# A change to a kernel

A Trainium2 kernel in raw Bass. Each change is traced through the code before it is run; then its result is given, and at the end why.

## The inputs

From the reference program:

~~~python
D_MODEL = 1024
BATCH = 1
SEQ = 128
DEPTH = 2
DEC_BATCH = 1
DEC_SEQ = 256
PAST_LEN = 128
GRID_W = 64
N_EVEN = (DEPTH + 1) // 2
N_ODD = DEPTH // 2
H_RET = 4
RET_DK = 128
RET_DV = 128
RET_W = H_RET * RET_DV
RET_CHUNK = 128
H_DIFF = 4
DIFF_QK = 64
DIFF_V = 128
DIFF_W = H_DIFF * DIFF_V
Q_BLOCK = 128
ROPE_BASE = 10000.0
HY_BANDS = 16
HY_EMB = 1 + 2 * HY_BANDS
HY_FH = 64
HY_DECAY_TARGET = 1e-2
HY_FAST = 0.3
HY_SLOW = 1.5
HY_SHIFT = 0.05
N_EXPERTS = 16
N_GROUPS = 4
TOP_K = 2
D_FF_EXPERT = 512
ALPHA = (2 * DEPTH) ** 0.25
BETA = (8 * DEPTH) ** -0.25
LN_EPS = 1e-5
kernel_name = 'hybrid_retention_diffattn_hyena_moe_diffusion_step'
~~~

The reference program's inputs, by name, type and shape:

~~~text
x_prompt: float32 [1, 128, 1024]
x_sample: float32 [1, 256, 1024]
cache_diff_k: float32 [1, 1, 128, 4, 128]
cache_diff_v: float32 [1, 1, 128, 4, 128]
state_ret_fwd: float32 [1, 1, 4, 128, 128]
state_ret_bwd: float32 [1, 1, 4, 128, 128]
c: float32 [1, 1024]
c_ctx: float32 [1024]
ada_w: float32 [2, 1024, 6144]
ada_b: float32 [2, 6144]
ln_w: float32 [2, 2, 1024]
ln_b: float32 [2, 2, 1024]
ev_w_in: float32 [1, 1024, 3584]
ev_w_out: float32 [1, 1024, 1024]
ret_decay_fwd: float32 [1, 4]
ret_decay_bwd: float32 [1, 4]
ret_gn_w: float32 [1, 512]
diff_lambda: float32 [1, 4, 64]
diff_subln_w: float32 [1, 128]
hy_w_in: float32 [1, 1024, 3072]
hy_conv_w: float32 [1, 3, 3072]
hy_conv_b: float32 [1, 3072]
hy_ffn_w1: float32 [1, 33, 64]
hy_ffn_b1: float32 [1, 64]
hy_ffn_w2: float32 [1, 64, 64]
hy_ffn_b2: float32 [1, 64]
hy_ffn_w3: float32 [1, 64, 2048]
hy_freq: float32 [1, 64]
hy_filter_bias: float32 [1, 1024]
hy_w_out: float32 [1, 1024, 1024]
router_w: float32 [1024, 16]
router_bias: float32 [16]
moe_w_gate: float32 [2, 16, 1024, 512]
moe_w_up: float32 [2, 16, 1024, 512]
moe_w_down: float32 [2, 16, 512, 1024]
~~~

## The kernel

This version passes the check below. Parts that the changes do not touch are left out, as marked.

~~~python
import math
from contextlib import ExitStack
import concourse.bass as bass
from concourse import mybir
import numpy as np
F32 = mybir.dt.float32
I32 = mybir.dt.int32
ACT = mybir.ActivationFunctionType
ALU = mybir.AluOpType
AX = mybir.AxisListType.X
P = 128
D = 1024
KT = D // P
NT = 3
T = NT * P
# ... lines 16 to 18 left out
NE = 16
NG = 4
FT = 4
BLK = 32
HALF = 256
MAX_BLOCKS = NE + 2 * T // BLK
# ... lines 25 to 38 left out
FIRST_PAIRS = {0: (3, 4), 1: (0, 1), 2: (6, 7), 3: (9, 10)}
FIRST_DOWNS = {0: 8, 1: 2, 2: 5}
def slots_of_places():
    pairs, downs, pair_from, down_from = dict(FIRST_PAIRS), dict(FIRST_DOWNS), {}, {}
    for n, place in enumerate(range(len(FIRST_PAIRS), len(EXPERT_ORDER))):
        pair_from[place] = EXPERT_ORDER[n]
        pairs[place] = pairs[pair_from[place]]
    for n, place in enumerate(range(len(FIRST_DOWNS), len(EXPERT_ORDER))):
        down_from[place] = EXPERT_ORDER[n]
        downs[place] = downs[down_from[place]]
    return pairs, downs, pair_from, down_from
# ... lines 50 to 54 left out
STAGING = RING - 1
# ... lines 56 to 58 left out
def pair_chunks(layer, q):
    return [("ada", layer, 2 * q), ("ada", layer, 2 * q + 1)]
def matrix_chunks(name, first, last):
    return [(name, 0, c) for c in range(first, last)]
BEFORE = (pair_chunks(0, 0) + pair_chunks(0, 1) + matrix_chunks("ev_in", 0, 3) + pair_chunks(0, 3) + matrix_chunks("ev_in", 3, 7)
# ... lines 64 to 70 left out
def ring_slots():
    experts = [slot for place in range(NE)
               for slot in (*PLACE_PAIR[place], PLACE_DOWN[place])]
    slots = [(i + 2) % STAGING for i in range(len(BEFORE))] + experts
    slots += [0, 1, 3, 4, 2, 0, 1, 3, 4, 2, 0, 1, 3, 4, 2, 0, 3, 4] + experts
    seen = [0] * MOE_RING
    held, full, before = [None] * MOE_RING, [], []
    for n, slot in enumerate(slots):
# ... lines 79 to 82 left out
    return slots, full, before
SLOT, FULL, PREVIOUS = ring_slots()
K_ID, K_TRI, K_ONE, K_KEYG, K_KEYE, K_WF, K_LEFT, K_J, K_RANK, K_BEFORE, K_FOLD, K_SLOT = 0, 128, 256, 384, 388, 404, 407, 408, 409, 422, 678, 694
K_N, K_ALL = 694, 694 + 2 * BLK
# ... lines 87 to 94 left out
def constants():
# ... lines 96 to 110 left out
    keep[:, K_SLOT:K_SLOT + 2 * BLK] = np.arange(2 * BLK)
# ... lines 112 to 121 left out
    for tile in range(2):
        t = np.arange(tile * P, tile * P + P)
        for width, c0, s0 in ((128, M_RC, M_RS), (64, M_DC, M_DS)):
            quarter = width // 4
            inv = (10000.0 ** (-np.arange(quarter, dtype=np.float32) / quarter)).astype(np.float32)
            for a, pos in enumerate((t // 64, t % 64)):
                ang = (pos[:, None].astype(np.float32) * inv[None, :]).astype(np.float64)
                for two in range(2):
                    at = tile * width + (2 * a + two) * quarter
                    mix[:, c0 + at:c0 + at + quarter] = np.cos(ang)
                    mix[:, s0 + at:s0 + at + quarter] = np.sin(ang) * (1 if two else -1)
    dft = np.zeros((P, DFT_N))
    for n, base, tiles in ((n_ctx, 0, 1), (n_smp, 256, 2)):
        for k, trig in enumerate((np.cos, np.sin)):
            for tile in range(tiles):
                width = tiles * P
                at = base + (k * tiles + tile) * width
                t = np.arange(tile * P, tile * P + P)
                dft[:, at:at + width] = trig(2 * np.pi * ((t[:, None] * np.arange(width)[None, :]) % n) / n)
    feats, wins = [], []
    for L in (CTX, T - CTX):
        t = np.linspace(0.0, 1.0, L, dtype=np.float32)[:, None].astype(np.float64)
        bands = np.linspace(1e-4, 15, 16, dtype=np.float32).astype(np.float64)
        ang = 2.0 * math.pi * bands[None, :] * np.arange(L)[:, None] / L
        feats.append(np.concatenate([t, np.cos(ang), -np.sin(ang)], axis=-1).T)
        deltas = np.abs(np.linspace(math.log(1e-2) / 1.5, math.log(1e-2) / 0.3, D, dtype=np.float32)).astype(np.float64)
        wins.append(np.exp(-t * deltas[None, :]) + 0.05)
    feats = np.concatenate(feats, axis=1)
    win = np.concatenate(wins, axis=0)
    return {k: np.ascontiguousarray(v, dtype=np.float32) for k, v in
            dict(c_keep=keep, c_mix=mix, c_dft=dft, c_feat=feats, c_win=win).items()}
def trunk_program(nc, a, out):
    ctx = ExitStack()
    with ctx:
        def sb(name, shape, dt=F32):
            return ctx.enter_context(nc.sbuf_tensor(name, shape, dt))
        def sem(name):
            return ctx.enter_context(nc.semaphore(name))
        ring = sb("ring", [P, RING, CHUNK])
        x = sb("x", [P, NT, D])
        whole = sb("arena", [P, HT_ROOM + 20480])
        hT = whole[:, 0:KT * T].rearrange("p (k t) -> p k t", t=T)
        arena = whole[:, HT_ROOM:HT_ROOM + 20480]
        keep = sb("keep", [P, K_N])
# ... lines 166 to 172 stand in the diff
        slots = nc.dram_tensor("slot_rows", [(MAX_BLOCKS + 4) * BLK, D], F32).ap()
        gates = nc.dram_tensor("gate_rows", [2, 2, 2, D], F32).ap()
        def at(off, *dims, rows=P, src=arena):
            n = math.prod(dims)
            v = src[0:rows, off:off + n]
            if len(dims) == 2:
                return v.rearrange("p (a b) -> p a b", b=dims[1])
            if len(dims) == 3:
                return v.rearrange("p (a b c) -> p a b c", b=dims[1], c=dims[2])
            return v
        top = [0]
        def tiny(*dims, rows=P):
            off = top[0]
            top[0] += math.prod(dims)
            return at(off, *dims, rows=rows, src=small)
        ident = keep[:, K_ID:K_ID + P]
        tri = keep[:, K_TRI:K_TRI + P]
        ones = keep[:, K_ONE:K_ONE + P]
        xf = x[:, :, :].rearrange("p t d -> p (t d)")
        hf = hT[:, :, :].rearrange("p k t -> p (k t)")
        router_w = tiny(KT, 32)
        router_b = tiny(NE)
        condT = tiny(KT * 2 + 32)
        modT = tiny(48, 2)
        gn_w = tiny(512)
        slot_row = gn_w[:, 0:2 * BLK]
        last_sum, less_mean = gn_w[:, 304:306], gn_w[:, 306:308]
        ln_cols = gn_w[:, 2 * BLK:2 * BLK + 2 * KT]
        ln_col_rows = gn_w[0:2 * KT, P:2 * P]
        shift_part = gn_w[:, 2 * P:2 * P + 2 * KT].rearrange("p (k g) -> p k g", g=2)
        lam_in = tiny(4, 64)
        subln = tiny(P)
        decay = tiny(2 * H)
        lg = tiny(2 * H)
        lgt = tiny(4, 2 * H)
        g_chunk = tiny(2 * H)
# ... lines 209 to 233 left out
        zeros = at(18432, D, rows=BLK)
# ... lines 235 to 245 left out
        slot_in = at(19456, 512, rows=2 * BLK)
        slot_inT = at(19968, KT, BLK)
        silu_g = at(20224, FT, BLK)
        act_rows = at(20352, FT, BLK)
        act_T = at(4096, FT, BLK)
        slot_out = [at(4224, 512, rows=2 * BLK), at(6400, 512, rows=2 * BLK)]
        slot_ahead = [at(5376, 512, rows=2 * BLK), at(5888, 512, rows=2 * BLK)]
# ... lines 253 to 295 left out
        nblk, base, blk, weight, rank, places = [at(R0 + 540 + 16 * k, n) for k, n in enumerate((NE, NE, NE, NE, SORTED, NE))]
        slot_f = at(5376, 2 * NT)
        in_slot, pick = at(6400, 2, NT, 2 * BLK), at(4224, NT, 2 * BLK)
# ... lines 299 to 341 left out
        mask_rdy, pos_mm, table_rdy, idx_rdy, trips_rdy, order_rdy, zeroed, scattered, ret_rs = [sem(n) for n in (
            "mask_ready", "pos_mm", "table_ready", "idx_ready", "trips_ready", "order_ready", "zeroed", "scattered", "ret_scales")]
        pick_rdy, pick_mm = sem("pick_ready"), sem("pick_mm")
        MS = [{n: sem(f"{n}_{layer}") for n in (
            "row_in0", "row_in1", "row_rdy", "rowT_mm", "rowT", "gu_mm", "silu", "gated", "act", "down_mm", "evac_dve", "evac_act",
            "stored0", "stored1")} for layer in range(2)]
# ... lines 348 to 361 left out
        OUT_DMAS = 4
        def cols(w, c):
            return w[:, c * 512:(c + 1) * 512].rearrange("(k p) n -> p k n", p=P)
        def chunk_of(n):
            return BEFORE[n] if n < MOE0 else BETWEEN[n - HYBRID1]
        def chunk_at(*what):
            return BEFORE.index(what) if what in BEFORE else HYBRID1 + BETWEEN.index(what)
        def chunk_src(n):
            name, layer, c = chunk_of(n)
            return cols(a[{"ada": "ada_w", "ev_in": "ev_w_in", "ev_out": "ev_w_out", "hy_in": "hy_w_in", "hy_out": "hy_w_out"}[name]][layer], c)
        FIRST_CHUNKS = range(4)
        def used(n):
            name, layer, c = chunk_of(n)
            if n in FIRST_CHUNKS:
                return ada_mm, 2
            if name == "ada":
                return ada_mm, ADA_ORDER.index((layer, c // 2)) + 1
            if name == "ev_in":
                return proj_mm, NT * (c + 1)
            if name == "hy_in":
                return hy_mm, 4 * (c + 1)
            return mix_mm[0 if name == "ev_out" else 1], 2 * NT - 1 + c
        def full(n):
            return ring_full[SLOT[n]], FULL[n]
        def slot_of(n):
            s = SLOT[n]
            if s >= 9:
                return whole[:, (s - 9) * CHUNK:(s - 8) * CHUNK]
            return ring[:, s, :] if s < RING else at(SPARE + (s - RING) * CHUNK, CHUNK)
        def first_pair_rows(n):
            return slot_of(n).rearrange("p (k n) -> p k n", k=2)
        def slot8(n):
            return slot_of(n).rearrange("p (k n) -> p k n", k=KT)
        def slot4(n):
            return slot_of(n).rearrange("p (k n) -> p k n", k=FT)
        def pair_of(n):
# ... lines 398 to 403 stand in the diff
            src = src[bass.ds(e * rows, rows), :].rearrange("(p k) n -> p k n", p=P)
            dst = slot8(s + j) if j < 2 else slot4(s + j)
            sp.dma_start(dst, src).then_inc(ring_full[SLOT[s + j]], 16)
        block = ctx.enter_context(nc.Block())
        def counter(eng, name, value):
            reg = eng.alloc_register(name)
            eng.reg_mov(reg, value)
            return reg
        def wait_counted(eng, semaphore, reg, step):
            eng.wait_ge(semaphore, reg)
            eng.reg_add(reg, reg, step)
        def norm_gate_rows(pool):
            pool.wait_ge(gate_out[1], 64)
            for group in range(2):
                pool.dma_start(at(LN_ROWS + (2 + group) * D, D), gates[0, 1, group:group + 1, :].to_broadcast([P, D])).then_inc(lnrow_in, 16)
        def tile_row(n, kind, half):
            return at(TILE_ROWS[n // 2][kind][half], 512)
        def tile_rows(pool, n):
            l = n // 2
            pool.wait_ge(gate_out[n], 64)
            for kind, src in enumerate((gates[l, 0, 0:1, :], gates[l, 0, 1:2, :], a["ln_w"][l, 0:1, :], a["ln_b"][l, 0:1, :])):
                for half in range(2):
                    pool.dma_start(tile_row(n, kind, half), src[:, half * 512:half * 512 + 512].to_broadcast([P, 512])).then_inc(lnrow_in, 16)
        def ln_sum(n, t):
            return picked[:, t, 0, :]
        def pool_gates(pool, n):
            l, q = GATE_PAIRS[n]
            pool.wait_ge(mod_row, ADA_ORDER.index((l, q)) + 1)
            for j in range(4):
                pool.dma_start(gates[l, n % 2, :, j * HALF:j * HALF + HALF],
                               mod_rows[q][j * 32:j * 32 + 2, :]).then_inc(gate_out[n], 16)
        def pool_moe(pool, l):
            S = MS[l]
            pool.wait_ge(idx_rdy, l + 1)
            pool.wait_ge(htok_act, 6 * (l + 1))
            if l == 0:
                pool.wait_ge(zeroed, 16 * ZERO_DMAS)
            for r in range(2):
                for t in range(NT):
                    pool.indirect_dma_start(slots[:, :], bass.IndirectOffsetOnAxis(ap=idx[:, r * NT + t:r * NT + t + 1], axis=0),
                                            h_tok[:, t, :], None).then_inc(scattered, 16)
# ... lines 445 to 477 stand in the diff
            pool.tensor_tensor(idle, wsel[:, 0, 0:1], wsel[:, 0, 0:1], ALU.add).then_inc(pool_chain, 1)
            pool.wait_ge(pool_chain, 2 * l + 3)
            for t in range(NT):
                for r in range(2):
                    pool.indirect_dma_start(picked[:, t, r, :], None, slots[:, :],
                                            bass.IndirectOffsetOnAxis(ap=idx[:, r * NT + t:r * NT + t + 1], axis=0)).then_inc(gathered[t], 16)
        def hy_half_loads(pool, half):
            for k in range(2):
                pool.dma_start(w3[half][:, k, :], a["hy_ffn_w3"][0][:, k * D + half * 512:k * D + half * 512 + 512]).then_inc(taps_in[half], 16)
            pool.dma_start(win[half], a["c_win"][:, half * 512:half * 512 + 512].rearrange("(t p) n -> p t n", p=P)).then_inc(taps_in[half], 16)
        ROPED = (QR, KR, QD, KD)
        def act_proj_count(c):
            return sum(1 if k in ROPED else NT for k in range(c + 1))
        def dve_proj_count(c):
            return sum(2 if k in ROPED else 0 for k in range(c + 1))
        def act_ada(act, l, q, b):
            act.wait_ge(ada_mm, ADA_ORDER.index((l, q)) + 1)
            act.activation(mod_rows[q], b[:, 0:HALF], ACT.Copy).then_inc(mod_row, 1)
        def modulation_due(m):
            return 1 + max(COLUMN_PAIRS.index((m // 2, 3 * (m % 2) + i)) for i in range(2)) + (1 if m >= 2 else 0)
        def pe_condition(pe):
            pe.wait_ge(cond_act, 1)
            pe.transpose(bank[7][:, 0:16], cond_rows, ident[0:16, 0:16]).then_inc(condT_mm, 1)
            pe.wait_ge(condT_rdy, 1)
        def pe_ada(pe, l, q, b):
            chunks = [chunk_at("ada", l, 2 * q + odd) for odd in range(2)]
            for n in chunks:
                pe.wait_ge(*full(n))
            for k in range(KT):
                for j in range(4):
                    pe.matmul(b[32 * j:32 * j + 32, 0:HALF], condT[:, 2 * k:2 * k + 32], slot8(chunks[j // 2])[:, k, j % 2 * HALF:j % 2 * HALF + HALF],
                              start=k == 0, stop=False)
            for j in range(4):
                i = 12 * l + 2 * q + j // 2
                last = pe.matmul(b[32 * j:32 * j + 32, 0:HALF], ident[:, i:i + 1].to_broadcast([P, 32]),
# ... lines 513 to 609 left out
        def pe_mixer(pe):
# ... lines 611 to 631 left out
            for s, (kz, t) in enumerate(KZ):
# ... lines 633 to 673 left out
            def values(u):
# ... lines 675 to 677 left out
                for j, v in enumerate(vs):
# ... lines 679 to 747 left out
        def pe_moe(pe, l, first):
            S = MS[l]
# ... lines 750 to 772 left out
            begin, end, after = 0, *[pe.value_load(table[0:1, begin_of[i]:begin_of[i] + 1], min_val=i, max_val=MAX_BLOCKS) for i in (1, 2)]
            pe.wait_ge(pick_rdy, l + 1)
            for t in range(NT):
                for q in range(4):
                    block, h = divmod(q, 2)
                    last = pe.matmul(bank[2][q * BLK:(q + 1) * BLK, :], pick[:, t, block * BLK:(block + 1) * BLK],
                                     h_tok[:, t, h * 512:(h + 1) * 512], start=t == 0, stop=t == NT - 1)
            last.then_inc(pick_mm, 1)
            def rows_to_channels():
                wait_counted(pe, S["row_rdy"], rows_due, 1)
                for j in range(4):
                    last = pe.transpose(bank[0][:, j * 2 * BLK:(j + 1) * 2 * BLK], slot_in[:, j * P:(j + 1) * P], ident[0:2 * BLK, 0:2 * BLK])
                last.then_inc(S["rowT_mm"], 1)
            def gate_and_up(s, k):
                both = pair_of(s)
                for q in range(4):
                    last = pe.matmul(bank[1][q * BLK:(q + 1) * BLK, 0:HALF], slot_inT[:, k, :],
                                     both[:, :, k, q * P:(q + 1) * P], start=k == 0, stop=k == KT - 1)
                return last
            def down(s, f):
                for tile, q in enumerate((0, 2, 1, 3)):
                    last = pe.matmul(bank[5][tile * BLK:(tile + 1) * BLK, 0:HALF], act_T[:, f, :],
                                     slot4(s + 2)[:, f, q * HALF:(q + 1) * HALF], start=f == 0, stop=f == FT - 1)
                return last
            def block_of_expert(b, s):
                pe.wait_ge(S["rowT"], b + 1)
                for k in range(KT):
                    last = gate_and_up(s, k)
                last.then_inc(S["gu_mm"], 1)
                rows_to_channels()
                pe.wait_ge(S["act"], b * 2 + 1)
                pe.wait_ge(S["evac_dve"], b + 1)
                pe.wait_ge(S["evac_act"], b + 1)
                pe.wait_ge(*full(s + 2))
                down(s, 0)
                down(s, 1)
                pe.wait_ge(S["act"], b * 2 + 2)
                down(s, 2)
                down(s, 3).then_inc(S["down_mm"], 1)
            pe.sem_inc(S["rowT_mm"], 1)
            rows_to_channels()
            for i, place in enumerate(EXPERT_ORDER):
                n = first + 3 * place
                if i:
                    after = pe.value_load(table[0:1, begin_of[i + 2]:begin_of[i + 2] + 1], min_val=i + 2, max_val=MAX_BLOCKS) if i + 1 < NE else None
                for j in range(2):
                    pe.wait_ge(*full(n + j))
                with pe.Fori(begin, end) as b:
                    block_of_expert(b, n)
                begin, end = end, after
            blocks = pe.value_load(table[0:1, NE:NE + 1], min_val=NE, max_val=MAX_BLOCKS)
            pe.wait_ge(S["down_mm"], blocks)
# ... lines 825 to 831 stand in the diff
        def pe_hyena(pe):
            pe.wait_ge(hT_act, 4 + 2)
            pe.wait_ge(hT_dve, 4 + 3)
            for c in range(HY_T):
                n = chunk_at("hy_in", 0, c // 4)
                pe.wait_ge(*full(n))
                if c >= 3:
                    pe.wait_ge(hy_dve, c - 2)
                if c == 2:
                    pe.wait_ge(dft_in, 16 * 4)
                    pe.matmul(bank[7][0:FH, 0:T], w1, feat, start=True, stop=True).then_inc(fmm, 1)
                if c == 5:
                    pe.wait_ge(fsin, 1)
                    pe.matmul(bank[7][0:FH, 0:T], w2, sinT, start=True, stop=True).then_inc(fmm, 1)
                for k in range(KT):
                    last = pe.matmul(bank[c % 3][:, 0:T], slot8(n)[:, k, (c % 4) * P:(c % 4 + 1) * P], hT[:, k, :],
                                     start=k == 0, stop=k == KT - 1)
                last.then_inc(hy_mm, 1)
            pe_ada(pe, 1, 2, bank[3])
            pe.wait_ge(hy_dve, HY_T)
            pe.wait_ge(fsin, 2)
            def taps(u):
                pe.wait_ge(taps_in[u // NT], 16 * 3)
                for semaphore, value in tap_banks_read[u]:
                    pe.wait_ge(semaphore, value)
                for r in range(2):
                    last = pe.matmul(bank[tap_bank(u) + r], sinT[:, u % NT * P:(u % NT + 1) * P], w3[u // NT][:, r, :],
                                     start=True, stop=True)
                last.then_inc(tap_mm, 1)
            tap_banks_read = [[], [], [(tap_dve, 1)], [(us_dve, 2)], [(us_dve, 3), (inv_dve, 4)], [(tap_dve, 4)]]
            def input_to_tokens(half):
                if half:
                    pe.wait_ge(ut_act, NT)
                for t in range(NT):
                    for j in range(4):
                        last = pe.transpose(bank[4 + t][:, j * P:(j + 1) * P], ufT[:, 4 * half + j, t * P:(t + 1) * P], ident)
# ... lines 868 to 940 left out
        ZERO_DMAS = (MAX_BLOCKS + 4) // ZERO_STEP
# ... lines 942 to 1134 left out
        def dve_tiles(dve, link, n):
# ... lines 1136 to 1139 left out
                dve.wait_ge(x_again, 32)
            for t in range(NT):
                halves = [x[:, t, 512 * half:512 * half + 512] for half in range(2)]
                for half, xh in enumerate(halves):
                    dve.wait_ge(mix_mm[l], 2 * t + half + 1)
                    y = bank[2 * t + half]
                    link(dve.tensor_tensor(y, y, tile_row(n, 0 if t == 0 else 1, half), ALU.mult))
                    link(dve.scalar_tensor_tensor(xh, xh, ALPHA, y, ALU.mult, ALU.add))
                    last = dve.bn_stats(stats[:, t, 6 * half:6 * half + 6], xh)
                link(last)
                dve.bn_aggr(mv[:, t, :], stats[:, t, :]).then_inc(tile_var, 1)
                dve.wait_ge(tile_sd, NT * l + t + 1)
                link(dve.reciprocal(rstd[:, t:t + 1], sd[:, t:t + 1]))
                for half, xh in enumerate(halves):
                    link(dve.scalar_tensor_tensor(xh, xh, mv[:, t, 0:1], tile_row(n, 2, half), ALU.subtract, ALU.mult))
                    dve.scalar_tensor_tensor(xh, xh, rstd[:, t:t + 1], tile_row(n, 3, half), ALU.mult, ALU.add).then_inc(x_half, 1)
            t = NT - 1
            dve.wait_ge(modT_rdy, modulation_due(m))
            dve.wait_ge(xT_half, 2 * NT * (l + 1))
            for k in (6, 7):
                last = dve.tensor_scalar(hT[:, k, t * P:(t + 1) * P], x_place(t, k),
                                         scale(k, 1), shift(k, 1), ALU.mult, ALU.add)
            last.then_inc(tile_dve, 1)
        def act_moe(act, l):
            S = MS[l]
            act.wait_ge(rlog_mm, l + 1)
            act.activation(score.rearrange("p t e -> p (t e)"), bank[7][:, 0:NT * NE], ACT.Sigmoid).then_inc(rscore, 1)
            for u in range(6):
                act.wait_ge(htok_mm, 6 * l + u + 1)
                act.activation(h_tok[:, u // 2, :].rearrange("p (k j s) -> p j s k", k=KT, j=KT)[:, u % 2 * 4:u % 2 * 4 + 4],
                               bank[u].rearrange("p (j s k) -> p j s k", j=4, k=KT), ACT.Copy).then_inc(htok_act, 1)
            act.wait_ge(pick_mm, l + 1)
            act.activation(slot_in, bank[2][0:2 * BLK, :], ACT.Copy).then_inc(S["row_rdy"], 1)
            act.wait_ge(S["rowT_mm"], 2)
            act.activation(slot_in, bank[2][2 * BLK:4 * BLK, :], ACT.Copy).then_inc(S["row_rdy"], 1)
            act.wait_ge(trips_rdy, l + 1)
# ... lines 1176 to 1186 stand in the diff
                    act.wait_ge(S["evac_act"], pair * 2 + (odd + 2))
                    act.wait_ge(S["evac_dve"], pair * 2 + (odd + 2))
                    act.wait_ge(scattered, 16 * 6 * (l + 1))
                    for h in range(2):
                        act.dma_start(slots[bass.ds((pair * 2 + odd) * BLK, BLK), h * 512:(h + 1) * 512],
                                      slot_out[odd][h * BLK:(h + 1) * BLK, :]).then_inc(S[f"stored{odd}"], 16)
            act.wait_ge(S["down_mm"], pairs * 2)
            return pairs
        def act_blocks_stored(act, l, pairs):
            act.wait_ge(MS[l]["stored1"], pairs * 32 + 32)
            act.activation(warm, eps_col, ACT.Copy)
        def dve_moe(dve, link, l):
            S = MS[l]
            dve.wait_ge(rscore, l + 1)
            dve.wait_ge(router_in, 32)
            link(dve.tensor_tensor(sel, score, router_b.rearrange("p (o e) -> p o e", o=1).to_broadcast([P, NT, NE]), ALU.add))
            s4 = sel.rearrange("p t (g q) -> p (t g) q", q=4)
            dve.tensor_tensor(hi2, s4[:, :, 0:4:2], s4[:, :, 1:4:2], ALU.max)
            link(dve.tensor_tensor(lo2, s4[:, :, 0:4:2], s4[:, :, 1:4:2], ALU.min))
            dve.tensor_tensor(m1, hi2[:, :, 0], hi2[:, :, 1], ALU.max)
            dve.tensor_tensor(m2, hi2[:, :, 0], hi2[:, :, 1], ALU.min)
            link(dve.tensor_tensor(gs, lo2[:, :, 0], lo2[:, :, 1], ALU.max))
            link(dve.tensor_tensor(m2, m2, gs, ALU.max))
            link(dve.tensor_tensor(gs, m1, m2, ALU.add))
            def first_max(o, src, key, n):
                link(dve.tensor_reduce(rmx, src, AX, ALU.max))
                mb = rmx.rearrange("p (t o) -> p t o", o=1).to_broadcast([P, NT, n])
                link(dve.tensor_tensor(o, src, mb, ALU.is_equal))
                link(dve.tensor_tensor(o, o, key.rearrange("p (o e) -> p o e", o=1).to_broadcast([P, NT, n]), ALU.mult))
                link(dve.tensor_reduce(rmx, o, AX, ALU.max))
                link(dve.tensor_tensor(o, o, mb, ALU.is_equal))
            g3 = gs.rearrange("p (t g) -> p t g", g=NG)
            p3 = pen.rearrange("p (t g) -> p t g", g=NG)
            first_max(p3, g3, keep[:, K_KEYG:K_KEYG + NG], NG)
            link(dve.tensor_scalar(pen, pen, -1.0, BIG, ALU.add, ALU.mult))
            link(dve.tensor_tensor(selm.rearrange("p t (g q) -> p (t g) q", q=4), s4,
                                   pen.rearrange("p (g o) -> p g o", o=1).to_broadcast([P, NT * NG, 4]), ALU.add))
            key = keep[:, K_KEYE:K_KEYE + NE]
            first_max(oh0, selm, key, NE)
            link(dve.scalar_tensor_tensor(selm, oh0, -BIG, selm, ALU.mult, ALU.add))
            first_max(oh1, selm, key, NE)
            dve.tensor_tensor(mask, oh0, oh1, ALU.add).then_inc(mask_rdy, 1)
            for r, oh in enumerate((oh0, oh1)):
# ... lines 1230 to 1234 left out
                link(dve.tensor_tensor(wsel[:, r, :], wsel[:, r, :], wsel[:, 2, :], ALU.mult))
            dve.wait_ge(pos_mm, l + 1)
            tot = bank[6][:, NT * NE:(NT + 1) * NE]
            key = keep[:, K_KEYE:K_KEYE + NE]
            link(dve.tensor_scalar(blk, tot, 1.0 / BLK, 0.5 - 0.5 / BLK, ALU.mult, ALU.add))
            dve.scalar_tensor_tensor(weight, tot, float(NE), key, ALU.mult, ALU.add)
            link(dve.tensor_scalar(blk, blk, ROUND, None, ALU.add))
            link(dve.tensor_scalar(blk, blk, ROUND, 1.0, ALU.subtract, ALU.max))
            def along(v, n, m=SORTED):
                return v.rearrange("p (o e) -> p o e", o=1).to_broadcast([P, n, m])
            def across(v, n, m=SORTED):
                return v.rearrange("p (e o) -> p e o", o=1).to_broadcast([P, n, m])
            rest = weight[:, FIRST:NE]
            link(dve.tensor_tensor(square, across(rest, SORTED), along(rest, SORTED), ALU.is_gt))
            link(dve.tensor_reduce(rank, square, AX, ALU.add))
            link(dve.tensor_tensor(at_place, across(keep[:, K_RANK:K_RANK + SORTED], SORTED), along(rank, SORTED), ALU.is_equal))
            dve.tensor_copy(nblk[:, 0:FIRST], blk[:, 0:FIRST])
            link(dve.tensor_tensor(square, at_place, along(blk[:, FIRST:NE], SORTED), ALU.mult))
            link(dve.tensor_reduce(nblk[:, FIRST:NE], square, AX, ALU.add))
            link(dve.tensor_tensor(full_square, keep[:, K_BEFORE:K_BEFORE + NE * NE].rearrange("p (a b) -> p a b", b=NE),
                                   along(nblk, NE, NE), ALU.mult))
            link(dve.tensor_reduce(begins[:, 0:NE], full_square, AX, ALU.add))
            dve.tensor_tensor(begins[:, NE:NE + 1], begins[:, NE - 1:NE], nblk[:, NE - 1:NE], ALU.add)
            dve.tensor_copy(base[:, 0:FIRST], begins[:, 0:FIRST])
            link(dve.tensor_tensor(square, at_place.rearrange("p a e -> p e a"), along(begins[:, FIRST:NE], SORTED), ALU.mult))
            link(dve.tensor_reduce(base[:, FIRST:NE], square, AX, ALU.add))
            pos = bank[6][:, 0:NT * NE].rearrange("p (t e) -> p t e", e=NE)
            link(dve.scalar_tensor_tensor(soff, along(base, NT, NE), float(BLK), pos, ALU.mult, ALU.add))
            both = oh01.rearrange("p r t e -> p r (t e)")
            link(dve.tensor_tensor(eq2.rearrange("p r t e -> p r (t e)"), both,
                                   soff.rearrange("p t e -> p (t e)").rearrange("p (o n) -> p o n", o=1).to_broadcast([P, 2, NT * NE]), ALU.mult))
            link(dve.tensor_reduce(slot_f, eq2.rearrange("p r t e -> p (r t) e"), AX, ALU.add))
            dve.tensor_copy(idx[:, :], slot_f).then_inc(idx_rdy, 1)
            dve.tensor_copy(table[0:1, :], begins[0:1, :]).then_inc(table_rdy, 1)
            dve.wait_ge(ck_in, 64)
# ... lines 1270 to 1277 stand in the diff
            dve.tensor_copy(trips[0:1, :], pairs_f[0:1, :]).then_inc(trips_rdy, 1)
            link(dve.tensor_tensor(square, at_place, along(key[:, FIRST:NE], SORTED), ALU.mult))
            link(dve.tensor_reduce(places[:, FIRST:NE], square, AX, ALU.add))
# ... lines 1281 to 1287 stand in the diff
                up = bank[1][:, P:2 * P].rearrange("p (r f) -> p f r", f=FT)[:, 2 * half:2 * half + 2, :]
                two = slice(2 * half, 2 * half + 2)
                dve.tensor_tensor(act_rows[:, two, :], silu_g[:, two, :], up, ALU.mult).then_inc(S["gated"], 1)
                dve.wait_ge(S["gated"], pair * 4 + (2 * odd + half + 1))
                dve.transpose(act_T[:, two, :].rearrange("p f s -> p (f s)"),
                              act_rows[:, two, :].rearrange("p f s -> p (f s)")).then_inc(S["act"], 1)
            dve.sem_inc(S["evac_dve"], 1)
            dve.wait_ge(S["rowT_mm"], 2)
            rows_in()
            with dve.Fori(0, pairs) as pair:
                for odd in range(2):
                    dve.wait_ge(S["silu"], pair * 2 + (odd + 1))
                    gated(pair, odd, 0)
                    gated(pair, odd, 1)
                    dve.wait_ge(S["rowT_mm"], pair * 2 + (odd + 3))
                    rows_in()
                    dve.wait_ge(S["down_mm"], pair * 2 + (odd + 1))
                    dve.wait_ge(S[f"stored{odd}"], pair * 32 + 32)
                    dve.tensor_copy(slot_out[odd][:, 0:HALF], bank[5][0:2 * BLK, 0:HALF]).then_inc(S["evac_dve"], 1)
        @block.sync
        def _(sp):
            for dst, src in ((cond_rows[0:8, :], a["c_ctx"].rearrange("(k p) -> k p", p=P)),
                             (cond_rows[8:16, :], a["c"][0].rearrange("(k p) -> k p", p=P)), (keep[:, :], a["c_keep"][:, 0:K_N])):
                sp.dma_start(dst, src).then_inc(first_in, 16)
            sp.wait_ge(bias_zero, 1)
            sp.dma_start(ada_bias[0:24, :], a["ada_b"].rearrange("l (c n) -> (l c) n", n=512)).then_inc(first_in, 16)
            def load(n):
                before = PREVIOUS[n]
                if before is not None and MOE0 <= before < HYBRID1:
                    expert_through(0, (before - MOE0) // 3, (before - MOE0) % 3)
                elif before is not None:
                    sp.wait_ge(*used(before))
                if chunk_of(n) == ("hy_in", 0, 0):
                    sp.wait_ge(gathered[NT - 1], 32)
                if n in FIRST_CHUNKS:
                    rows = a["ada_w"][0][n * 2 * P:(n + 1) * 2 * P, 0:2 * D].rearrange("(k p) n -> p k n", p=P)
                    sp.dma_start(first_pair_rows(n), rows).then_inc(ring_full[SLOT[n]], 16)
                else:
                    sp.dma_start(slot8(n), chunk_src(n)).then_inc(ring_full[SLOT[n]], 16)
            def expert_through(layer, e, j):
                ends = sp.value_load(table[0:1, bass.ds(NEXT_PLACE[e], 1)], min_val=1, max_val=MAX_BLOCKS)
                if j < 2:
                    sp.wait_ge(MS[layer]["gu_mm"], ends)
                else:
                    sp.wait_ge(MS[layer]["down_mm"], ends)
            def load_moe(layer, first):
                for e in (1, 2, 0):
                    if e == 2 and layer == 0:
                        sp.wait_ge(cT_mm, KT)
                        sp.wait_ge(out_done, 16 * OUT_DMAS)
                    if e == 2 and layer == 1:
                        sp.wait_ge(inv_dve, KT)
                        sp.wait_ge(lnrow_in, ROWS_DUE[2])
                    for j in range(3):
                        n = first + 3 * e + j
                        if SLOT[n] == STAGING:
                            sp.wait_ge(modT_mm, (COLUMN_PAIRS.index((0, 4)) + 1, len(COLUMN_PAIRS))[layer])
                            sp.wait_ge(gate_out[2 * layer], 64)
                            sp.wait_ge(gate_out[2 * layer + 1], 64)
                        elif SLOT[n] < STAGING:
                            sp.wait_ge(*used(PREVIOUS[n]))
                        expert_matrix(sp, layer, e, first + 3 * e, j)
                sp.wait_ge(htok_mm, 6 * (layer + 1))
                expert_matrix(sp, layer, 3, first + 9, 0)
# ... lines 1352 to 1358 stand in the diff
                sp.wait_ge(order_rdy, layer + 1)
                for place in range(FIRST, NE):
                    e = sp.value_load(order[0:1, place:place + 1], min_val=FIRST, max_val=NE - 1)
                    for j in range(3):
                        if j == 2:
                            expert_through(layer, DOWN_FROM[place], 2)
                        elif j == 0:
                            expert_through(layer, PAIR_FROM[place], 0)
                        expert_matrix(sp, layer, e, first + 3 * place, j)
            for n in range(MOE0):
                load(n)
            load_moe(0, MOE0)
            for n in range(HYBRID1, MOE1):
                load(n)
            load_moe(1, MOE1)
            sp.wait_ge(gate_out[3], 64)
            expert_through(1, NE - 2, 2)
            for group in range(2):
                sp.dma_start(at(LN_ROWS + group * D, D), gates[1, 1, group:group + 1, :].to_broadcast([P, D])).then_inc(last_rows, 16)
            for k, name in enumerate(("ln_w", "ln_b")):
                sp.dma_start(at(LN_ROWS + (2 + k) * D, D), a[name][1, 1:2, :].to_broadcast([P, D])).then_inc(last_rows, 16)
            for t in range(2):
                sp.wait_ge(x_rdy, NT + t + 1)
                sp.dma_start(out[0][0] if t == 0 else out[1][0, 0:P, :], x[:, t, :]).then_inc(x_out, 16)
            for half in range(2):
                sp.wait_ge(x_rdy, NT + 3 + half)
                sp.dma_start(out[1][0, P:2 * P, half * 512:half * 512 + 512], x[:, 2, half * 512:half * 512 + 512]).then_inc(x_out, 16)
            sp.wait_ge(x_out, 16 * 4)
            sp.wait_ge(out_done, 16 * OUT_DMAS)
        @block.gpsimd
        def gpsimd_program(pool):
            pool.wait_ge(*full(chunk_at("ada", 0, 3)))
            for dst, src in ((decay[:, 0:H], a["ret_decay_fwd"].to_broadcast([P, H])),
                             (decay[:, H:2 * H], a["ret_decay_bwd"].to_broadcast([P, H])),
                             (lam_in.rearrange("p a b -> p (a b)"), a["diff_lambda"].rearrange("o a b -> o (a b)").to_broadcast([P, 256])),
                             (subln, a["diff_subln_w"].to_broadcast([P, P]))):
                pool.dma_start(dst, src).then_inc(const_in, 16)
            pool.dma_start(mixc, a["c_mix"]).then_inc(mixc_in, 16)
            pool.dma_start(gn_w, a["ret_gn_w"].to_broadcast([P, 512])).then_inc(const_in, 16)
            pool.dma_start(ffn_cols[:, 0:1], a["hy_freq"][0].rearrange("(p o) -> p o", o=1)).then_inc(const_in, 16)
# ... lines 1399 to 1401 left out
            for j, name in enumerate(("hy_ffn_b1", "hy_ffn_b2")):
# ... lines 1403 to 1411 left out
            rows = slots.rearrange("(b r) n -> r b n", r=BLK)
            for b in range(0, MAX_BLOCKS + 4, ZERO_STEP):
                pool.dma_start(rows[:, b:b + ZERO_STEP, :],
                               zeros.rearrange("p (o n) -> p o n", o=1).to_broadcast([BLK, ZERO_STEP, D])).then_inc(zeroed, 16)
# ... lines 1416 to 1430 left out
            for k, name in enumerate(("ln_w", "ln_b")):
# ... lines 1432 to 1453 left out
        @block.tensor
# ... lines 1455 to 1477 left out
        @block.scalar
        def scalar_program(act):
# ... lines 1480 to 1569 left out
            pairs = act_moe(act, 0)
            act_norm(act, link)
            act_blocks_stored(act, 0, pairs)
# ... lines 1573 to 1596 left out
            pairs = act_moe(act, 1)
            act_last(act, link)
            act_blocks_stored(act, 1, pairs)
        @block.vector
        def vector_program(dve):
# ... lines 1602 to 1668 left out
            for s, (kz, t) in enumerate(KZ):
# ... lines 1670 to 1672 left out
            for t in (1, 2):
                for k, xi in enumerate((xi_f, xi_b)):
# ... lines 1675 to 1826 left out
def kernel(**inputs):
# ... lines 1828 to 1835 left out
    outs = [nc.dram_tensor(f"out_{i}_dram", shape, F32, kind="ExternalOutput").ap() for i, shape in enumerate(_OUTS)]
# ... lines 1837 to 1839 left out
~~~

## The check

Each version is built for the chip and then run in the instruction-level simulator with its race detector on. The run must end, and the outputs must be finite and agree with the reference within bounds. A version can fail by a data race, a semaphore race, a deadlock, NaN or inf, wrong values, a read of memory that it has not written, or a refusal by the build. The simulator fills memory that was never written with NaN and refuses most reads of bytes that still belong to an earlier tile.

## Change 1, to the kernel above

~~~diff
--- before.py
+++ after.py
@@ -166,7 +166,7 @@
         small = sb("small", [P, 1760])
         idx = sb("idx", [P, 2 * NT], I32)
         table = sb("table", [1, NE + 1], I32)
-        trips = sb("trips", [1, 3], I32)
+        trips = sb("trips", [1, 2], I32)
         order = sb("order", [1, NE], I32)
         ada_bias = sb("ada_bias", [P, 512])
         bank = [ctx.enter_context(nc.psum_tensor(f"bank{i}", [P, 512], F32))[:, :] for i in range(8)]
@@ -398,6 +398,10 @@
             s = SLOT[n]
             two = whole[:, 0:2 * CHUNK] if s == 9 else ring[:, s:s + 2, :].rearrange("p w c -> p (w c)") if s < RING else at(SPARE + (s - RING) * CHUNK, 2 * CHUNK)
             return two.rearrange("p (w k n) -> p w k n", w=2, k=KT)
+        def rows_in(queue, layer, block, odd):
+            for h in range(2):
+                queue.dma_start(slot_ahead[odd][h * BLK:(h + 1) * BLK, :],
+                                slots[bass.ds(block * BLK, BLK), h * 512:(h + 1) * 512]).then_inc(MS[layer][f"row_in{odd}"], 16)
         def expert_matrix(sp, layer, e, s, j):
             src = a[("moe_w_gate", "moe_w_up", "moe_w_down")[j]][layer].rearrange("e d f -> (e d) f")
             rows = D if j < 2 else 512
@@ -445,33 +449,25 @@
             pool.wait_ge(table_rdy, l + 1)
             blocks = pool.value_load(table[0:1, NE:NE + 1], min_val=NE, max_val=MAX_BLOCKS)
             pool.wait_ge(trips_rdy, l + 1)
-            pairs = pool.value_load(trips[0:1, 0:1], min_val=NE // 2 + 1, max_val=MAX_BLOCKS // 2 + 1)
-            stores = pool.value_load(trips[0:1, 1:2], min_val=NE // 2, max_val=MAX_BLOCKS // 2)
-            odd_stores = pool.value_load(trips[0:1, 2:3], min_val=NE // 2, max_val=MAX_BLOCKS // 2)
+            stores = pool.value_load(trips[0:1, 0:1], min_val=NE // 2, max_val=MAX_BLOCKS // 2)
+            odd_stores = pool.value_load(trips[0:1, 1:2], min_val=NE // 2, max_val=MAX_BLOCKS // 2)
             pool.wait_ge(order_rdy, l + 1)
             pool.wait_ge(scattered, 16 * 6 * (l + 1))
-            def rows_ahead(block, odd):
-                for h in range(2):
-                    pool.dma_start(slot_ahead[odd][h * BLK:(h + 1) * BLK, :],
-                                   slots[bass.ds(block * BLK, BLK), h * 512:(h + 1) * 512]).then_inc(S[f"row_in{odd}"], 16)
-            rows_ahead(2, 0)
-            rows_ahead(3, 1)
-            with pool.Fori(1, pairs) as pair:
+            with pool.Fori(1, stores + 1) as pair:
                 for odd in range(2):
                     pool.wait_ge(S[f"row_in{odd}"], pair * 32)
                     pool.wait_ge(S["rowT_mm"], pair * 2 + (odd + 1))
                     pool.tensor_tensor(idle, wsel[:, 0, 0:1], wsel[:, 0, 0:1], ALU.add)
                     pool.tensor_copy(slot_in, slot_ahead[odd]).then_inc(S["row_rdy"], 1)
                     pool.wait_ge(S["row_rdy"], pair * 2 + (odd + 1))
-                    rows_ahead(pair * 2 + (odd + 2), odd)
             before_last = pool.value_load(table[0:1, NE - 1:NE], min_val=NE - 1, max_val=MAX_BLOCKS)
             pool.wait_ge(S["down_mm"], before_last)
             pool.tensor_tensor(idle, wsel[:, 0, 0:1], wsel[:, 0, 0:1], ALU.add).then_inc(pool_chain, 1)
             pool.wait_ge(pool_chain, 2 * l + 2)
             if l == 0:
                 norm_gate_rows(pool)
-            for odd in range(2):
-                pool.wait_ge(S[f"row_in{odd}"], pairs * 32)
+            pool.wait_ge(S["row_in0"], stores * 32 + 32)
+            pool.wait_ge(S["row_in1"], stores * 32)
             pool.wait_ge(S["stored0"], stores * 32 + 32)
             pool.wait_ge(S["stored1"], odd_stores * 32 + 32)
             pool.wait_ge(S["rowT"], blocks + 1)
@@ -825,7 +821,7 @@
             for name in ("gu_mm", "rowT_mm", "down_mm"):
                 pe.sem_inc(S[name], 1)
             pe.wait_ge(trips_rdy, l + 1)
-            stores = pe.value_load(trips[0:1, 1:2], min_val=NE // 2, max_val=MAX_BLOCKS // 2)
+            stores = pe.value_load(trips[0:1, 0:1], min_val=NE // 2, max_val=MAX_BLOCKS // 2)
             pe.wait_ge(S["rowT"], stores * 2 + 1)
             pe.wait_ge(S["evac_dve"], stores * 2 + 1)
             pe.wait_ge(S["evac_act"], stores * 2 + 1)
@@ -1176,11 +1172,13 @@
             act.sem_inc(S["stored0"], 32)
             act.sem_inc(S["stored1"], 32)
             act.sem_inc(S["evac_act"], 1)
-            pairs = act.value_load(trips[0:1, 1:2], min_val=NE // 2, max_val=MAX_BLOCKS // 2)
+            pairs = act.value_load(trips[0:1, 0:1], min_val=NE // 2, max_val=MAX_BLOCKS // 2)
             with act.Fori(0, pairs) as pair:
                 for odd in range(2):
                     act.wait_ge(S["gu_mm"], pair * 2 + (odd + 1))
                     act.activation(silu_g, bank[1][:, 0:P].rearrange("p (r f) -> p f r", f=FT), ACT.Silu).then_inc(S["silu"], 1)
+                    act.wait_ge(S["row_rdy"], pair * 2 + (odd + 2))
+                    rows_in(act, l, pair * 2 + (odd + 3), 1 - odd)
                     act.wait_ge(S["down_mm"], pair * 2 + (odd + 1))
                     act.wait_ge(S[f"stored{odd}"], pair * 32 + 32)
                     act.activation(slot_out[odd][:, HALF:2 * HALF], bank[5][2 * BLK:4 * BLK, 0:HALF], ACT.Copy).then_inc(S["evac_act"], 1)
@@ -1270,8 +1268,8 @@
             link(dve.tensor_tensor(in_slot.rearrange("p r t s -> p (r t) s"), slot_f.rearrange("p (n o) -> p n o", o=1).to_broadcast([P, 2 * NT, 2 * BLK]),
                                    slot_row.rearrange("p (o s) -> p o s", o=1).to_broadcast([P, 2 * NT, 2 * BLK]), ALU.is_equal))
             dve.tensor_tensor(pick, in_slot[:, 0], in_slot[:, 1], ALU.add).then_inc(pick_rdy, 1)
-            pairs_f = at(6112, 3)
-            for k, over in enumerate((0.75, 0.25, -0.25)):
+            pairs_f = at(6112, 2)
+            for k, over in enumerate((0.25, -0.25)):
                 link(dve.tensor_scalar(pairs_f[:, k:k + 1], begins[:, NE:NE + 1], 0.5, over, ALU.mult, ALU.add))
             link(dve.tensor_scalar(pairs_f, pairs_f, ROUND, None, ALU.add))
             link(dve.tensor_scalar(pairs_f, pairs_f, ROUND, None, ALU.subtract))
@@ -1281,7 +1279,7 @@
             link(dve.tensor_scalar(places[:, FIRST:NE], places[:, FIRST:NE], -1.0, float(NE), ALU.mult, ALU.add))
             dve.tensor_copy(order[0:1, FIRST:NE], places[0:1, FIRST:NE]).then_inc(order_rdy, 1)
             dve.wait_ge(trips_rdy, l + 1)
-            pairs = dve.value_load(trips[0:1, 1:2], min_val=NE // 2, max_val=MAX_BLOCKS // 2)
+            pairs = dve.value_load(trips[0:1, 0:1], min_val=NE // 2, max_val=MAX_BLOCKS // 2)
             def rows_in():
                 return dve.tensor_copy(slot_inT.rearrange("p (h j) s -> p h j s", h=2), bank[0][:, 0:HALF].rearrange("p (j h s) -> p h j s", j=4, h=2)).then_inc(S["rowT"], 1)
             def gated(pair, odd, half):
@@ -1352,7 +1350,7 @@
                 sp.wait_ge(table_rdy, layer + 1)
                 sp.wait_ge(scattered, 16 * 6 * (layer + 1))
                 sp.wait_ge(pick_mm, layer + 1)
-                sp.wait_ge(MS[layer]["row_in0"], 32)
+                rows_in(sp, layer, 2, 0)
                 expert_matrix(sp, layer, 3, first + 9, 1)
                 expert_through(layer, DOWN_FROM[3], 2)
                 expert_matrix(sp, layer, 3, first + 9, 2)
~~~

### Trace

1. Hunks in order.
   - `trips` shrinks from three to two int32 entries.
   - New `rows_in(queue, layer, block, odd)`: two DMAs from DRAM `slots` into `slot_ahead[odd]`, each adding 16 to `row_in{odd}`.
   - Pool: `pairs` and `rows_ahead` go; the loop becomes `Fori(1, stores + 1)`; the final waits on `row_in0` and `row_in1` change.
   - PE: `stores` read from `trips[0]`.
   - ACT: `pairs` read from `trips[0]`; inside the loop a wait on `row_rdy` and `rows_in(act, l, pair * 2 + (odd + 3), 1 - odd)`.
   - DVE: `pairs_f` gets two columns (0.25, -0.25) at 6112; DVE's `pairs` comes from `trips[0]`.
   - SP: the wait `row_in0 >= 32` becomes `rows_in(sp, layer, 2, 0)`.

2. Trip counts, with N blocks. Column 0 is round(N/2 + 0.25): N=20 gives 10, N=21 gives round(10.75)=11, so `stores` = ceil(N/2). Column 1 is round(N/2 - 0.25): 10 and 10. All readers moved down by one index: Pool, PE, ACT, DVE. The copy `trips[0:1, :]` from `pairs_f[0:1, :]` is 2 to 2. This closes. The local name `rows_in()` in `dve_moe` shadows the outer one only inside that function; its calls take no arguments, so they agree.

3. Does the producer chain count correctly? SP loads block 2 into `slot_ahead[0]`: `row_in0` = 32. ACT at block b = 2*pair+odd loads block b+3 into buffer 1-odd, which is the parity of b+3.
   - b=0: block 3, buffer 1, `row_in1` = 32.
   - b=1: block 4, buffer 0, `row_in0` = 64.
   - b=2: block 5, buffer 1, `row_in1` = 64.
   Pool at pair 1 waits 32 on each, at pair 2 waits 64. At stores=10 ACT has made 10 loads per parity: `row_in1` = 320 and `row_in0` = 352. Pool's closing waits are `stores * 32 + 32` = 352 and 320. They match.

4. Can a load overwrite `slot_ahead` before the copy? The copy of block m raises `row_rdy` to m+1. ACT at b waits `row_rdy >= b+2`, the copy of block b+1, the last user of that buffer. At b=0 it waits for 2, which ACT's own two increments meet; buffer 1 has then held no rows. Good. SP's 32 on `row_in0` cannot mix with ACT's next 32, because ACT waits for `row_rdy >= 3`, after Pool's `row_in0 >= 32`.

5. Is there a cycle? At b ACT needs the copy of b+1, which needs `rowT_mm >= b+2` and the load issued at b-2 (or by SP for block 2). PE's start gives `rowT_mm` = 2, and each block adds one before it needs `act`. At b=1: the copy of block 2 needs `rowT_mm >= 3`, reached in block 0. For odd N=21, the last Pool wait is 11*2+2 = 24; PE's total is 1+1+21 plus the closing `sem_inc`, 24. Even N=20: the wait is 22, which PE reaches without it. `row_rdy` ends at 2+2*stores, above ACT's last wait 2*stores+1. No deadlock is seen.

6. Bounds: N=40, stores=20, last loaded block 39+3 = 42; `slots` has 44 blocks. Inside. The unused tail blocks were zeroed or hold rows, so they are written memory, provided the zeroing and the scatter come first.

7. Does a store of block b collide with its own load? Before storing b, ACT has waited `row_rdy >= b+2`, after the copy of b, which follows the load's full semaphore. For b=0 and 1 no load was made. Closed.

8. Who orders the new DRAM reads after the scatter? Pool writes `slots` with six indirect DMAs, `.then_inc(scattered, 16)`. The old reads were on Pool after `pool.wait_ge(scattered, 16 * 6 * (l + 1))`. SP's new read follows `sp.wait_ge(scattered, 16 * 6 * (layer + 1))`: closed. ACT's first read stands at pair 0, odd 0, right after `act.wait_ge(S["row_rdy"], pair * 2 + (odd + 2))`. ACT's only wait on `scattered` comes later in the same trip, before the stores. Program order puts the read of block 3 (rows 96..127) ahead of it.

9. Does something else carry the order to ACT at b=0?
   - `row_rdy >= 2`: met by ACT's own two activations; Pool adds nothing earlier, since its first copy needs `rowT_mm >= 3`.
   - `trips_rdy`: DVE, which in the printed lines waits on router results, `pos_mm`, `ck_in`, not on `scattered`.
   - `gu_mm >= 1`: PE, after `rowT >= 1` (DVE) and the `full` waits of the first expert. SP loads places 1, 2 and 0 before its own `scattered` wait; place 3 has its down matrix behind `expert_through(layer, DOWN_FROM[3], 2)`, so it cannot be first.
   - `pick_mm`, `htok_act`: come from reading `h_tok`, not from the scatter's completion; blocks 0 and 1 are picked by matmul exactly without DRAM.
   - `stored0` and `stored1` are seeded by ACT itself.
   No printed edge leads from the scatter's completion to this read. PE lines 750 to 772 and DVE lines 1230 to 1234 are left out; a wait there could change this, but nothing printed suggests one.

10. Would queue placement help? The scatter is on Pool's queue, the read on ACT's. The Trainium skill's page "DMA: Bandwidth & Descriptors" says nothing orders DMAs across the engines and that a DMA reading what an earlier one wrote must wait on its completion semaphore before issue. In layer 0 the scatter's targets include block 3, since at least 16 blocks exist and 768 rows are spread over them. So it is a true write/read pair. Later reads, from b=1 on, follow the `scattered` wait of trip 0.

11. Scratch under the new loads. `pairs_f` at 6112 lies in `slot_ahead[1]` (5888..6399); ACT writes there after `trips_rdy`: closed. SP's load covers 5376..5887, where `slot_f` lies; `pick_mm` follows `pick_rdy`, after its last read: closed. Pool's old load also stood after `order_rdy`, and SP's load and the matrix after it no longer do. Whether `square`, `at_place` or `places` lie under them depends on `R0` and lines left out; this stays open and would be the same kind of fault.

12. Weighing. Counts, parities, bounds and the deadlock check hold. The missing edge of steps 8 to 10 exists on every schedule: ACT's first `rows_in` reads `slots` before ACT waits for `scattered`. Values may still come out right if the scatter lands early, but the race detector should report the pair in layer 0. The forecast is a data race in DRAM.

Verdict before the run: it fails with a data race (chance of passing: 12 in 100).

### Result

The version failed with a data race.

~~~text
RaceCondition: Single-core race (core 0)
READ(slot_rows) without proper synchronization with prior op WRITE(slot_rows) that updates scattered to 16, but this READ only waited on scattered >= 0. Both are SDMA packets (numbered per (queue, engine) ring, over the whole run, in the order their producers registered them): prior is packet #54 on SWDGE queue 0 (qPoolDynamic) engine 4; current is packets on HWDGE queue of Activation (qActDynamicHW) engines 0,1,2,3,4,5,6,7,8,9,10,11,12,13,14,15 (#2 on engine 0): different DMA queues, and nothing but a waited semaphore orders packets across queues. Remedy: wait the earlier DMA's semaphore befo [cut]
Prior Instruction I-1463 :  PL DMACopy out=[dt.float32@slot_rows_set:[[1024, 1408], [1, 1024]]] in=[dt.float32@arena_set+4096:[[24576, 128], [1, 1024]], dt.int32@idx_set:[[6, 128], [1, 1]], R[Pool_last_index_1461]] queue=qPoolDynamic mode=Copy oob_is_err=True cce_op=AluOpType.bypass single_packet=False ant_dge_precooked=False  update:S[scattered]+=16
Current Instruction I-6729 : ACT DMACopy out=[dt.float32@arena_set+9984:[[24576, 32], [1, 512]], R64[Activation_bcreg0_lo:Activation_bcreg0_hi]] in=[dt.float32@slot_rows_set:R[Activation_tmp_6727][[1024, 32], [1, 512]], R64[Activation_bcreg0_lo:Activation_bcreg0_hi]] queue=qActDynamicHW mode=Copy oob_is_err=True cce_op=AluOpType.bypass single_packet=False ant_dge_precooked=True  update:S[row_in1_0]+=16
~~~

## Trying a fix

Steps 8 to 10 found it. I-1463 is Pool's scatter, writing `slot_rows` and updating `scattered` to 16; I-6729 is ACT's `rows_in` into `slot_ahead[1]` (4096 + 5888 = 9984), waiting `scattered` >= 0. The remedy is cut. Step 11's related loss: SP dropped the `order_rdy` implied by `row_in0`.

~~~diff
--- before.py
+++ after.py
@@ -1174,4 +1174,5 @@
             act.sem_inc(S["evac_act"], 1)
             pairs = act.value_load(trips[0:1, 0:1], min_val=NE // 2, max_val=MAX_BLOCKS // 2)
+            act.wait_ge(scattered, 16 * 6 * (l + 1))
             with act.Fori(0, pairs) as pair:
                 for odd in range(2):
@@ -1185,5 +1186,4 @@
                     act.wait_ge(S["evac_act"], pair * 2 + (odd + 2))
                     act.wait_ge(S["evac_dve"], pair * 2 + (odd + 2))
-                    act.wait_ge(scattered, 16 * 6 * (l + 1))
                     for h in range(2):
                         act.dma_start(slots[bass.ds((pair * 2 + odd) * BLK, BLK), h * 512:(h + 1) * 512],
@@ -1351,4 +1351,5 @@
                 sp.wait_ge(scattered, 16 * 6 * (layer + 1))
                 sp.wait_ge(pick_mm, layer + 1)
+                sp.wait_ge(order_rdy, layer + 1)
                 rows_in(sp, layer, 2, 0)
                 expert_matrix(sp, layer, 3, first + 9, 1)
~~~

ACT now waits for all six scatters before its first row load, and the same wait covers the later loads and stores. The scatter needs only ACT's earlier `htok_act`, so no cycle arises. SP again follows DVE's last routing copy, as the old `row_in0` wait implied. Counts and space are unchanged. The remaining risk is a hidden race from the new issuing queues, or one resting on left-out scratch addresses. Chance of passing: 84 in 100.

The patched version passed the check.

The run confirms that the patch cures the reported race and shows no second fault; it was not run on a chip. Not "only ACT's earlier `htok_act`": the scatter also waits on `idx_rdy`, which needs ACT's `rscore`, and in layer 0 on `zeroed`; ACT signals `htok_act` and `rscore` before the wait, and Pool issues the zeroing itself. ACT's first Silu now also follows the scatter, which the rule does not ask for. The `order_rdy` hunk rests on left-out addresses and, untested alone, is unproven.

## Why change 1 failed

The deciding rule is in the message and in the DMA page of the Trainium skill: across queues, as the message puts it, nothing but a waited semaphore orders one DMA's read after another's write, so here the wait has to stand before the first read is issued. Before the change the row reads stood on Pool behind its own `scattered` wait, and ACT's wait had only its stores to guard. A chip could read stale rows, though only if the scatter were that late.

The trace in hindsight. The trace's forecast was right, and steps 8 to 10 decided it. The message's "scattered >= 0" also settles step 9's doubt over the left-out PE and DVE lines. Step 9 has a slip that changes nothing: `htok_act` comes from ACT's writes of `h_tok`, not from reading it. Step 10 overstates that block 3 must be a scatter target, since an expert without rows still gets a block. Step 11 is right that SP's load "and the matrix after it" lost the order behind `order_rdy`. Its open doubt rested on left-out lines, among them the value of `R0`. The patched version orders that load and that matrix, but the change with only the `scattered` wait mended was not run, so whether the scratch really overlaps stays open.

To carry over. When a DMA that reads what another DMA wrote moves to another engine's queue, check that the new engine waits, before the first read and not later in the same loop trip, on the writer's completion semaphore or on a signal that follows such a wait, and list every other wait that stood before it at its old place.
